# A change to a kernel

A Trainium2 kernel in raw Bass. Each change is traced through the code before it is run; then its result is given, and at the end why.

## The inputs

From the reference program:

~~~python
D_MODEL = 2048
BATCH = 1
SEQ = 256
DEPTH = 2
HEAD_DIM = 128
A_HEADS = 8
A_WIDTH = A_HEADS * HEAD_DIM
DILATED_BRANCHES = ((128, 1), (512, 4), (2048, 16))
A_QBLOCK = 128
B_WIDTH = D_MODEL - A_WIDTH
B_GROUP = 16
B_GROUPS = B_WIDTH // B_GROUP
B_STATE = 64
DT_MIN = 1e-3
DT_MAX = 1e-1
C_HEADS = D_MODEL // HEAD_DIM
C_WIDTH = C_HEADS * HEAD_DIM
GRID_W = 64
NA_ROWS_MAX = 8
NA_COLS = 16
T5_BUCKETS = 32
T5_MAX_DISTANCE = 1024
D_FF = 4 * D_MODEL
RMS_EPS = 1e-6
NEG_INF = -1e30
N_EVEN = (DEPTH + 1) // 2
N_ODD = DEPTH // 2
kernel_name = "hybrid_dilated_s5_neighbourhood_encoder"
_drawn_inputs = setup_inputs
def setup_inputs(seed: int = 0) -> dict:
    key = jax.random.key(seed)
    ks = jax.random.split(key, 22)
    f32 = jnp.float32
    nrm = lambda k, shape, sc: (jax.random.normal(k, shape, f32) * sc)
    lam_im_init = jnp.pi * jnp.arange(B_STATE, dtype=f32)
    return {
        "x": nrm(ks[0], (BATCH, SEQ, D_MODEL), 1.0),
        "t5_bias": nrm(ks[1], (T5_BUCKETS, A_HEADS), 0.5),
        "ab_w_in": nrm(ks[2], (N_EVEN, D_MODEL, 3 * A_WIDTH + B_WIDTH), D_MODEL ** -0.5),
        "ab_w_out": nrm(ks[3], (N_EVEN, A_WIDTH + B_WIDTH, D_MODEL), (A_WIDTH + B_WIDTH) ** -0.5),
        "s5_lam_re": -0.5 + nrm(ks[4], (N_EVEN, 2, B_GROUPS, B_STATE), 0.01),
        "s5_lam_im": lam_im_init + nrm(ks[5], (N_EVEN, 2, B_GROUPS, B_STATE), 0.01),
        "s5_log_step": jax.random.uniform(ks[6], (N_EVEN, 2, B_GROUPS), f32,
                                          minval=math.log(DT_MIN), maxval=math.log(DT_MAX)),
        "s5_b_re": nrm(ks[7], (N_EVEN, B_GROUPS, B_STATE, B_GROUP), (2 * B_GROUP) ** -0.5),
        "s5_b_im": nrm(ks[8], (N_EVEN, B_GROUPS, B_STATE, B_GROUP), (2 * B_GROUP) ** -0.5),
        "s5_c_re": nrm(ks[9], (N_EVEN, 2, B_GROUPS, B_GROUP, B_STATE), (2 * B_STATE) ** -0.5),
        "s5_c_im": nrm(ks[10], (N_EVEN, 2, B_GROUPS, B_GROUP, B_STATE), (2 * B_STATE) ** -0.5),
        "s5_d": nrm(ks[11], (N_EVEN, B_WIDTH), 1.0),
        "s5_w_glu": nrm(ks[12], (N_EVEN, B_WIDTH, B_WIDTH), B_WIDTH ** -0.5),
        "c_w_qkv": nrm(ks[13], (N_ODD, D_MODEL, 3 * C_WIDTH), D_MODEL ** -0.5),
        "c_w_out": nrm(ks[14], (N_ODD, C_WIDTH, D_MODEL), C_WIDTH ** -0.5),
        "c_rpb": nrm(ks[15], (N_ODD, C_HEADS, 2 * NA_ROWS_MAX - 1, 2 * NA_COLS - 1), 0.5),
        "norm_mix": 1.0 + nrm(ks[16], (DEPTH, D_MODEL), 0.02),
        "norm_mlp": 1.0 + nrm(ks[17], (DEPTH, D_MODEL), 0.02),
        "mlp_w1": nrm(ks[18], (DEPTH, D_MODEL, D_FF), D_MODEL ** -0.5),
        "mlp_w2": nrm(ks[19], (DEPTH, D_FF, D_MODEL), D_FF ** -0.5),
        "norm_final": 1.0 + nrm(ks[20], (D_MODEL,), 0.02),
    }
def setup_inputs(seed=0):
    import zlib
    import numpy as np
    out = dict(_drawn_inputs(seed))
    spreads = {}
    factors = {'s5_lam_re': 8.0,
     's5_b_re': 3.516,
     's5_b_im': 3.508,
     's5_c_re': 3.501,
     's5_c_im': 3.49,
     'norm_mix': 6.109,
     'norm_final': 2.842}
    for name, (base, spread) in spreads.items():
        noise = np.random.default_rng([zlib.crc32(name.encode()), seed]).standard_normal(out[name].shape)
        drawn = base * np.exp(spread * noise) if base else spread * noise
        out[name] = __import__('jax').numpy.asarray(drawn.astype(out[name].dtype))
    for name, factor in factors.items():
        out[name] = (out[name] * factor).astype(out[name].dtype)
    return out
~~~

## The kernel

This version passes the check below. Parts that the changes do not touch are left out, as marked.

~~~python
from contextlib import ExitStack
import numpy as np
import concourse.bass as bass
from concourse import mybir
F32 = mybir.dt.float32
F32R = mybir.dt.float32r
ALU = mybir.AluOpType
ACT = mybir.ActivationFunctionType
AX_X = mybir.AxisListType.X
P = 128
D = 2048
T = 256
# ... lines 13 to 17 left out
QUARTER = FF // 4
# ... lines 19 to 22 left out
NT = 8
# ... lines 24 to 26 left out
QP = NPAIR // NQ
# ... lines 28 to 34 left out
RPB_PAD = 127
EPS = 1e-6
NEG = -1e30
SCALE = 1.0 / float(np.sqrt(HD))
BLK = 256
SUBK = 4
MAGIC = 12582912.0
TWO_PI = 2.0 * np.pi
C1 = 6.28125
C2 = float(np.round((TWO_PI - C1) * 2.0**20) / 2.0**20)
C3 = float(np.float32(TWO_PI - C1 - C2))
GELU_A = 0.044715
GELU_B = float(np.sqrt(2.0 / np.pi))
# ... lines 48 to 54 stand in the diff
J_QKV1 = J_MLP0 + 64
J_OUT1 = J_QKV1 + 24
J_MLP1 = J_OUT1 + 8
# ... lines 58 to 67 stand in the diff
    for _b in range(4):
        RING[_name + (_b,)] = len(RING)
RING_ALL = len(RING)
LAM, ARG, POWERS = 2, 3, 54
# ... lines 72 to 79 stand in the diff
    return o[:, h, part, :] if isinstance(h, int) else o[:, bass.ds(h, 1), part, :].rearrange("p o t -> p (o t)")
def build(nc, ins, out):
    ctx = ExitStack()
    KB = 1024
    arena = (nc.sbuf_base + 31) // 32 * 32
    def at(name, shape, off, dt=F32):
        return nc.alloc_sbuf_tensor_at(name, shape, dt, offset=arena + int(off))
    with ctx:
        def sem(name):
            return ctx.enter_context(nc.semaphore(name))
        raw = at("raw", [P, 4, SUBK, BLK], 0)
        whl = at("whl", [P, 4, SUBK, 2, BLK], 16 * KB, F32R)
        xf = at("xf", [P, KT, T], 16 * KB)
# ... lines 93 to 123 left out
        unat = at("unat", [P, NT, LC, NC], U0 + 64 * KB)
# ... lines 125 to 134 left out
        u = at("u", [P, NT, T], U0 + 96 * KB)
# ... lines 136 to 143 left out
        inner = at("inner", [P, NT, T], U0 + 54 * KB)
        o_b = at("o_b", [P, NT, 2, T], U0 + 64 * KB, F32R)
# ... lines 146 to 178 left out
        hi_done = sem("hi_done")
        lo_done = sem("lo_done")
        xf_done = sem("xf_done")
        subs_used = sem("subs_used")
# ... lines 183 to 211 left out
        gelu_square, gelu_in, gelu_tanh, gelu_out = sem("gelu_square"), sem("gelu_in"), sem("gelu_tanh"), sem("gelu_out")
        y_hi, y_split = sem("y_hi"), sem("y_split")
# ... lines 214 to 229 left out
        def mlp_stream(layer, j0):
            w1, w2 = ins["mlp_w1"][layer], ins["mlp_w2"][layer]
            for qu in range(4):
                cols = slice(QUARTER * qu, QUARTER * (qu + 1))
                yield (j0 + 16 * qu, 8, w1[:, cols])
                yield (j0 + 16 * qu + 8, 8, w2[cols, :])
# ... lines 236 to 240 left out
        def _(sp):
            def load_bias_c(h, b):
                for r in range(ROWS):
                    skew = bass.AP(tensor=rpb_dram.tensor, offset=(3 - r) * RPB_PAD + GRID_W - 1,
                                   ap=[[7 * RPB_PAD, HC], [HC * 7 * RPB_PAD - 1, GRID_W], [RPB_PAD, ROWS], [1, GRID_W]])
                    src = skew[bass.ds(h, 1)].rearrange("o p r c -> (o p) r c")
                    dst = bias_c[GRID_W * (r % 2):GRID_W * (r % 2 + 1), b, r // 2, :]
                    sp.dma_start(dst.rearrange("p (r c) -> p r c", r=ROWS), src).then_inc(bias_in[b], 16)
            def load_b():
                for i, name in enumerate(("s5_b_re", "s5_b_im")):
                    for d in range(2):
                        sp.dma_start(bn[NG * i:NG * (i + 1), d], ins[name][0]).then_inc(b_in, 16)
            def load_c():
                for i, name in enumerate(("s5_c_re", "s5_c_im")):
                    for d in range(2):
# ... lines 256 to 262 stand in the diff
            def load_first(n):
                j, s = n // 4, n % 4
                w = w_in[:, 3 * AW:4 * AW] if j < J_Q else w_in[:, 0:3 * AW]
                c = j if j < J_Q else j - J_Q
                raw_slot(n)
                sp.dma_start(raw[:, s], w.rearrange("(k p) n -> p k n", p=P)[:, SUBK * s:SUBK * (s + 1), c * BLK:(c + 1) * BLK]) \
                    .then_inc(raw_in[s], 16)
            def load_glu(g):
                raw_slot(4 * J_GLU + g)
                src = w_glu.rearrange("(k p) n -> p k n", p=P)[:, SUBK * (g % 2):SUBK * (g % 2 + 1), g // 2 * BLK:(g // 2 + 1) * BLK]
                sp.dma_start(raw[:, g % 4], src).then_inc(raw_in[g % 4], 16)
            def store_u(jb):
# ... lines 275 to 319 left out
            def load_x_again(tt):
                if tt == 0:
                    sp.wait_ge(round_mm, NROUND)
                else:
                    sp.wait_ge(gelu_out, NT)
# ... lines 325 to 333 left out
            for n in range(4 * J_GLU + 8):
                if n < 4 * J_GLU:
                    load_first(n)
                else:
                    load_glu(n - 4 * J_GLU)
# ... lines 339 to 362 left out
            for j0, n, w in STREAM:
                wk = w.rearrange("(k p) n -> p k n", p=P)
                if j0 == J_QKV1:
                    sp.wait_ge(rpb_out, 16 * 4)
                    with sp.Fori(0, n // 6) as i:
                        for p in range(24):
# ... lines 369 to 373 left out
                            sp.wait_ge(lo_done, i * 24 + split_subs(4 * j0 + p - 3))
                            src = wk[:, SUBK * s:SUBK * (s + 1),
                                     bass.ds(i * (2 * BLK) + (block % 3 * D + block // 3 * BLK), BLK)]
                            sp.dma_start(raw[:, s], src).then_inc(raw_in[s], 16)
# ... lines 378 to 383 left out
                with sp.Fori(0, n // 2) as i:
                    for p in range(8):
                        sp.wait_ge(lo_done, i * 8 + split_subs(4 * j0 + p - 3))
                        s = p % 4
                        src = wk[:, SUBK * s:SUBK * (s + 1), bass.ds(i * (2 * BLK) + p // 4 * BLK, BLK)]
                        sp.dma_start(raw[:, s], src).then_inc(raw_in[s], 16)
# ... lines 390 to 433 left out
        def _(a):
# ... lines 435 to 439 left out
            a.dma_start(grow[64:80, :], ins["norm_final"].rearrange("(k p) -> k p", p=P)).then_inc(gain_in, 16)
            a.wait_ge(dn_zero, 1)
            a.dma_start(dn[:, :, 0:CH], ins["s5_d"][0].rearrange("(g q c) -> g q c", q=4, c=CH)).then_inc(d_in, 16)
            a.wait_ge(step_in, 32)
            nc.scalar.activation(step[:], step[:], ACT.Exp).then_inc(par_exp, 1)
            a.wait_ge(ones_set, 2)
            for tt in range(2):
                a.wait_ge(x_in[tt], 16)
                nc.scalar.activation(xn[:, tt], xin[:, tt], ACT.Square, accum_out=tok[:, tt:tt + 1]).then_inc(tok_sq, 1)
            a.wait_ge(tok_sq, 2)
            nc.scalar.activation(tok[:, 0:2], tok[:, 0:2], ACT.Sqrt, bias=eps_c, scale=1.0 / D).then_inc(tok_std, 1)
            a.wait_ge(par_step, ARG)
# ... lines 452 to 462 stand in the diff
                t = tile0(j0 + jb) + (0 if glu_group is None else 2 * glu_group)
                a.wait_ge(subs_used, i * 8 + done)
                for n in range(2):
                    if t + n >= 2 * J_GLU + 2:
                        a.wait_ge(tiles_out, i * 4 + (t + n - 1))
                    nc.scalar.activation(half[:, n], psum[:, banks + n, T:2 * T], ACT.Copy).then_inc(half_done, 1)
            def block_step(i, j0, jb, last=False):
                high(i, j0, jb, 3)
                if not last:
                    for s in range(3):
                        high(i, j0, jb + 1, s)
                take_halves(i, j0, jb)
            def residual_blocks(j0, n, gains, first=0):
                for b in range(first, 8):
                    high(0, j0 + b, 0, 3)
                    for s in range(3):
                        high(0, j0 + b + 1, 0, s)
# ... lines 480 to 482 left out
            def input_high(n, gains, tiles):
                for kt in tiles:
                    a.wait_ge(x_ready, X_BEFORE[n] + kt + 1)
                    nc.scalar.activation(act[:, kt, 0, :], x[:, kt], ACT.Copy,
                                         scale=gcol[:, gains + kt:gains + kt + 1]).then_inc(act_hi, 1)
            def rms(n):
                a.wait_ge(norm_mm, n)
                nc.scalar.activation(rstd[:], psum[:, 7, 0:T], ACT.Sqrt, bias=eps_c, scale=1.0 / D).then_inc(norm_std, 1)
                if n == 2:
                    nc.scalar.activation(tok[:, 0:2], psum[:, 7, T:T + 2], ACT.Sqrt, bias=eps_c,
                                         scale=1.0 / D).then_inc(tok_std, 1)
            def mlp(n, j0, gains, next_gains=None):
                high(0, j0, 0, 3)
                input_high(n, gains, (KT - 2, KT - 1))
                for s in range(3):
                    high(0, j0, 1, s)
# ... lines 499 to 515 left out
            for s in range(3):
                high(0, 0, 0, s)
            for kt in range(KT):
# ... lines 519 to 521 left out
                nc.scalar.activation(act[:, kt, 0, :], psum[:, 4 + kt // 2 % 4, kt % 2 * T:(kt % 2 + 1) * T], ACT.Copy,
                                     scale=gcol[:, kt:kt + 1]).then_inc(act_hi, 1)
            high(0, 0, 0, 3)
# ... lines 525 to 530 left out
            def take_transposed(dst, n):
                nc.scalar.activation(dst, ring(n).rearrange("p (c i g) -> p c i g", c=4, i=2), ACT.Copy).then_inc(ring_ev, 1)
# ... lines 533 to 536 left out
            def take_t5():
                bank = ring(RING["T5", 0])
                nc.scalar.activation(t5sb[:], bank, ACT.Copy).then_inc(ring_ev, 1)
            def take_w(q, b):
                p = QP * q + 2 * b
                nc.scalar.activation(wv[:, p:p + 2].rearrange("p q i s -> p (q i s)"), ring(RING["W", q, b]),
                                     ACT.Copy).then_inc(ring_ev, 1)
            def take_in(q, b):
                p, bank = QP * q + 2 * b, ring(RING["IN", q, b])
                nc.scalar.activation(wv[0:NST, p:p + 2].rearrange("p q i s -> p (q i s)"), bank[0:NST], ACT.Copy)
                back = wv[NST:P, p:p + 2].rearrange("p q i (g s) -> p (q i g) s", g=2)
                nc.scalar.activation(back, bank[NST:P].rearrange("p (q s) -> p q s", s=NC)[:, :, ::-1], ACT.Copy).then_inc(ring_ev, 1)
            def power_tables():
                a.wait_ge(par_step, POWERS)
                fwd, bwd = slice(0, NST), slice(NST, P)
                nc.scalar.activation(aw[fwd], ptab[fwd, :, 1, ::-1], ACT.Copy).then_inc(aw_done, 1)
                nc.scalar.activation(aw[bwd], ptab[bwd, :, 1], ACT.Copy).then_inc(aw_done, 1)
                for k, sign in ((0, 1.0), (1, -1.0)):
                    nc.scalar.activation(af[fwd, k], ptab[fwd, k, 0], ACT.Copy, scale=sign).then_inc(af_done, 1)
                    nc.scalar.activation(af[bwd, k], ptab[bwd, k, 0, ::-1], ACT.Copy, scale=sign).then_inc(af_done, 1)
            def take_kernel(r):
# ... lines 558 to 560 left out
                nc.scalar.activation(dst[:, :, 0:LC - 1], bwd[:, :, 0:LC - 1], ACT.Copy).then_inc(k_ev, 1)
                nc.scalar.activation(dst[:, :, LC:LAGS], fwd[:, :, 1:LC], ACT.Copy).then_inc(k_ev, 1)
            def take_round(r):
# ... lines 564 to 569 left out
                nc.scalar.activation(y2[:, :, NC - 1:NC], fwd[:, :, NC - 1:NC], ACT.Copy).then_inc(y_back, 1)
                nc.scalar.activation(y2[:, :, 0:NC - 1], bwd[:, :, NC - 2::-1], ACT.Copy).then_inc(y_back, 1)
            def take_tiles(j):
                a.wait_ge(subs_used, 4 * (j + 1))
# ... lines 574 to 579 left out
                for n in range(2):
# ... lines 581 to 588 left out
                    nc.scalar.activation(dst, src, ACT.Copy).then_inc(tiles_out, 1)
            def after(j, s):
# ... lines 591 to 596 left out
                    if s in (1, 2):
                        take_c(2 * s - 2)
                        take_c(2 * s - 1)
                    if s == 3:
                        take_t5()
                for b in range(2):
                    if 2 <= j <= 5 and s < 2:
                        take_w(j - 2, 2 * s + b)
                    if 3 <= j <= 5 and s >= 2:
                        take_in(j - 3, 2 * (s - 2) + b)
                    if j == 6 and s < 2:
                        take_in(3, 2 * s + b)
# ... lines 609 to 615 stand in the diff
                    after(j, s)
                take_tiles(j)
# ... lines 618 to 627 stand in the diff
                    skew = bass.AP(tensor=t5_dram.tensor, offset=h * 512 + 255 - P * qt, ap=[[HA * 512 - 1, P], [1, T]])
                    a.dma_start(bias_a[:, h % 2, qt, :], skew).then_inc(bias_in[h % 2], 16)
            def exps(hh, b, ss, sums):
                a.wait_ge(sc_max, hh + 1)
                for qt in range(2):
                    extra = {"accum_out": stat[:, b, 1, qt:qt + 1]} if sums else {}
                    nc.scalar.activation(ss[:, b, qt], ss[:, b, qt], ACT.Exp,
                                         bias=stat[:, b, 0, qt:qt + 1], **extra).then_inc(exp_done, 1)
            def probs_high(hh, b, pt):
                a.wait_ge(pt_tr, hh + 1)
                if not (isinstance(hh, int) and hh < 2):
                    a.wait_ge(pv_mm, hh - 1)
                nc.scalar.activation(pt[:, b, :, 0, :], psum[:, 6 + b].rearrange("p (k t) -> p k t", k=2),
                                     ACT.Copy).then_inc(pt_hi, 1)
            def out_high(hh, b, dst):
                a.wait_ge(pv_mm, hh + 1)
                nc.scalar.activation(dst, psum[:, 6 + b, 0:T], ACT.Copy).then_inc(o_hi, 1)
            def probs_back(h):
# ... lines 646 to 648 left out
                nc.scalar.activation(pt_a[:, h % 2], psum[:, 6 + h % 2].rearrange("p (k t) -> p k t", k=2),
                                     ACT.Copy).then_inc(pt_ready, 1)
            load_bias_a(0)
            load_bias_a(1)
            exps(0, 0, ss_a, True)
            def scale_probs(h):
                a.wait_ge(inv_done, h + 1)
                for qt in range(2):
                    nc.scalar.activation(ss_a[:, h % 2, qt], ss_a[:, h % 2, qt], ACT.Copy,
                                         scale=stat[:, h % 2, 2, qt:qt + 1]).then_inc(prob_done, 1)
            def gelu_tanhs(t0):
                for t in (t0, t0 + 1):
                    a.wait_ge(gelu_in, t + 1)
                    nc.scalar.activation(inner[:, t], inner[:, t], ACT.Tanh, scale=GELU_A * GELU_B).then_inc(gelu_tanh, 1)
            scale_probs(0)
            gelu_tanhs(0)
            def y_high(t0):
                for t in (t0, t0 + 1):
                    a.wait_ge(gelu_out, t + 1)
                    nc.scalar.activation(act[:, NT + t, 0, :], u[:, t], ACT.Copy, scale=0.5).then_inc(y_hi, 1)
            for g in range(9):
                splits = HEAD_SPLITS[g]
                early = len(splits) // 2
                if g in (1, 3):
                    take_tiles(J_HEADS + g // 2)
                for n in splits[:early]:
                    high(0, n // 4, 0, n % 4)
                if g < HA:
                    probs_back(g)
                if g + 1 < HA:
                    exps(g + 1, (g + 1) % 2, ss_a, True)
                if g >= 1:
                    out_high(g - 1, (g - 1) % 2, o_s[:, g - 1, 0, :])
                if g + 1 < HA:
                    scale_probs(g + 1)
# ... lines 684 to 689 left out
                for n in splits[early:]:
                    high(0, n // 4, 0, n % 4)
                m = 2 * (g - 4)
                if 4 <= g < 8:
                    take_halves(0, J_GLU + m // 4, 0, glu_group=m // 2 % 2)
# ... lines 695 to 697 left out
                if 4 <= g < 8:
                    for f in (m, m + 1):
                        a.wait_ge(tiles_out, tile0(J_GLU) + f + 1)
                        nc.scalar.activation(ysum[:, f % 2], ysum[:, f % 2], ACT.Tanh, scale=0.5).then_inc(glu_tanh, 1)
            for f in range(NT):
                a.wait_ge(glu_out, f + 1)
                nc.scalar.activation(o_b[:, f, 0, :].rearrange("p (i j) -> p j i", j=LC),
                                     u[:, f].rearrange("p (j i) -> p j i", j=LC), ACT.Copy, scale=0.25).then_inc(ob_hi, 1)
            high(0, J_OUT0, 0, 3)
            for s in range(4):
                for g in (2 * s, 2 * s + 1):
                    a.wait_ge(x_tr, g + 1)
                    nc.scalar.activation(x[:, 2 * g:2 * g + 2].rearrange("p k t -> p (k t)"), psum[:, 4 + g % 4, :],
                                         ACT.Copy).then_inc(x_ready, 2)
                if s < 3:
                    high(0, J_OUT0, 1, s)
# ... lines 714 to 721 left out
            def qkv_blocks(turn, first=False):
                t3 = turn * 3
                for jb in range(6):
                    pair, kind = jb // 3, jb % 3
                    high(t3, J_QKV1, jb, 3)
                    if first and jb == 0:
                        input_high(2, 16, (KT - 2, KT - 1))
                    for k in range(3):
                        high(t3, J_QKV1, jb + 1, k)
# ... lines 731 to 744 left out
            high(0, J_OUT1, 0, 3)
            for s in range(3):
                high(0, J_OUT1, 1, s)
# ... lines 748 to 756 left out
            nc.scalar.activation(tok[:, 0:2], psum[:, 3, 0:2], ACT.Sqrt, bias=eps_c, scale=1.0 / D).then_inc(tok_std, 1)
            a.wait_ge(tok_inv, 3)
            for g in range(0, 8, 2):
                a.wait_ge(fin_tr, g + 1)
                nc.scalar.activation(outs[:, g], psum[:, (4 + g) % 8, :], ACT.Copy, scale=tok[:, 2:3]) \
                    .then_inc(fin_ev[0], 1)
        @block.vector
        def _(v):
            def ts(dst, src, c0, c1, op0=ALU.mult, op1=ALU.add):
                return nc.vector.tensor_scalar(dst, src, c0, c1, op0, op1)
            def tt(dst, s0, s1, op):
                return nc.vector.tensor_tensor(dst, s0, s1, op)
            def stt(dst, s0, c, s1, op0, op1):
                return nc.vector.scalar_tensor_tensor(out=dst, in0=s0, scalar=c, in1=s1, op0=op0, op1=op1)
# ... lines 771 to 775 left out
            def scale(dst, src, c, op=ALU.mult):
                return nc.vector.tensor_scalar(dst, src, c, None, op)
            R = [prm[:, k] for k in range(16)]
            def angles():
                v.wait_ge(lam_tr, 1)
                par_link(scale(R[0], psum[:, 2, 0:NG], -1e-4, ALU.min))
# ... lines 782 to 787 left out
                par_link(scale(R[4], R[4], MAGIC, ALU.subtract))
                par_link(stt(R[5], R[4], -C1, R[2], ALU.mult, ALU.add))
                par_link(stt(R[5], R[4], -C2, R[5], ALU.mult, ALU.add))
                par_link(stt(R[5], R[4], -C3, R[5], ALU.mult, ALU.add))
                par_link(scale(R[5], R[5], 0.25))
                par_link(tt(R[6], R[5], R[5], ALU.mult))
            def sines():
                par_link(scale(R[7], R[6], 1.0 / 362880))
                for c in (-1.0 / 5040, 1.0 / 120, -1.0 / 6):
                    par_link(stt(R[7], R[7], c, R[6], ALU.add, ALU.mult))
                par_link(stt(R[7], R[7], 1.0, R[5], ALU.add, ALU.mult))
                par_link(scale(R[8], R[6], -1.0 / 3628800))
                for c in (1.0 / 40320, -1.0 / 720, 1.0 / 24, -0.5):
                    par_link(stt(R[8], R[8], c, R[6], ALU.add, ALU.mult))
                par_link(scale(R[8], R[8], 1.0, ALU.add))
                for s_, c_, s2, c2 in ((7, 8, 11, 8), (11, 8, 13, 14)):
                    par_link(stt(R[s2], R[s_], 2.0, R[c_], ALU.mult, ALU.mult))
                    par_link(stt(R[12], R[s_], -2.0, R[s_], ALU.mult, ALU.mult))
                    par_link(scale(R[c2], R[12], 1.0, ALU.add))
            def roots():
# ... lines 808 to 815 left out
                par_link(stt(R[9], ar, 1.0, R[0], ALU.subtract, ALU.mult))
# ... lines 817 to 819 left out
                par_link(stt(R[9], ar, 1.0, R[1], ALU.subtract, ALU.mult))
                par_link(tt(R[10], ai, R[0], ALU.mult))
                par_link(tt(R[10], R[10], R[9], ALU.subtract))
                par_link(tt(zi, R[10], R[15], ALU.mult))
            def powers():
                def times(n, t0, t1):
                    xr, xi = ptab[:, 0, :, 0:n], ptab[:, 1, :, 0:n]
                    br, bi = [ptab[:, k, 1, n - 1].unsqueeze(1).unsqueeze(1).to_broadcast([P, 2, n, NG]) for k in range(2)]
                    par_link(tt(t0, xr, br, ALU.mult))
                    par_link(tt(t1, xi, bi, ALU.mult))
                    par_link(tt(ptab[:, 0, :, n:2 * n], t0, t1, ALU.subtract))
                    par_link(tt(t0, xr, bi, ALU.mult))
                    par_link(tt(t1, xi, br, ALU.mult))
                    par_link(tt(ptab[:, 1, :, n:2 * n], t0, t1, ALU.add))
                for n in (1, 2):
                    t0, t1 = [prm[:, 4 + 4 * k:4 + 4 * k + 2 * n].rearrange("p (k n) g -> p k n g", k=2) for k in range(2)]
                    times(n, t0, t1)
# ... lines 837 to 844 stand in the diff
                v.wait_ge(half_done, i * 4 + (t + n + 1 - 2 * J_GLU))
                tt(dst, psum[:, banks + n, 0:T], half[:, n], ALU.add).then_inc(tiles_out, 1)
                return i * 4 + (t + n + 1)
            def store(dst_of):
                def evac(i, j0, jb):
                    for n in range(2):
                        tile_sum(i, j0, jb, n, dst_of(i, j0, jb, n))
                return evac
            def residual(x0):
                def evac(i, j0, jb):
                    v.wait_ge(x_ready, i * 4 + (x0 + 2 * jb))
                    for n in range(2):
# ... lines 857 to 862 left out
            def squared_relu(h0):
                def evac(i, j0, jb):
# ... lines 865 to 867 left out
                    if not (isinstance(i, int) and i * 4 + h0 + 2 * jb == 0):
# ... lines 869 to 875 left out
                    for n in range(2):
                        v.wait_ge(relu_scaled, at_[n])
                        stt(hsq[:, n], ysum[:, n], 0.0, hsq[:, n], ALU.max, ALU.mult).then_inc(relu_sq, 1)
# ... lines 879 to 881 left out
                    for n in range(2):
                        v.wait_ge(hid_hi, at_[n])
                        tt(dst(n, 1), hsq[:, n], dst(n, 0).bitcast(F32), ALU.subtract).then_inc(hid_ready, 1)
                return evac
            def block_step(i, j0, jb, evac, last=False):
                low(i, j0, jb, 3)
                if not last:
                    for s in range(3):
                        low(i, j0, jb + 1, s)
# ... lines 891 to 898 left out
            def input_low(n, gains, tiles):
                for kt in tiles:
                    v.wait_ge(act_hi, KT * n + kt + 1)
                    stt(act[:, kt, 1, :], x[:, kt], gcol[:, gains + kt:gains + kt + 1],
                        act[:, kt, 0, :].bitcast(F32), ALU.mult, ALU.subtract).then_inc(act_ready, 1)
            def residual_blocks(j0, x0, n, gains, first=0):
                evac = residual(x0)
                for b in range(first, 8):
                    i, jb = b // 2, b % 2
                    low(i, j0, jb, 3)
                    for s in range(3):
                        low(i, j0, jb + 1, s)
# ... lines 911 to 938 left out
            for s in range(3):
                low(0, 0, 0, s)
            v.wait_ge(g_ready, 1)
            for kt in range(KT):
                v.wait_ge(act_hi, 2 * (kt // 2 + 1))
                stt(act[:, kt, 1, :], psum[:, 4 + kt // 2 % 4, kt % 2 * T:(kt % 2 + 1) * T], gcol[:, kt:kt + 1],
                    act[:, kt, 0, :].bitcast(F32), ALU.mult, ALU.subtract).then_inc(act_ready, 1)
            low(0, 0, 0, 3)
# ... lines 947 to 951 left out
            def in_weights(q, part):
# ... lines 953 to 964 left out
                tt(w, w, tmpd[:], ALU.add if part else ALU.subtract).then_inc(w_done, 1)
            def out_weights(k):
# ... lines 967 to 982 left out
                if k >= 4:
# ... lines 984 to 987 left out
                    else:
                        made = tt(here, here, tmpf[:], ALU.subtract)
# ... lines 990 to 1029 left out
                        out_weights(k)
                if (j, s) in SCAN_FIRST:
                    k = SCAN_SLOTS.index((j, s)) + 1
                    end = SCAN_FIRST[SCAN_SLOTS[k] if k < len(SCAN_SLOTS) else None]
                    for n in range(SCAN_FIRST[j, s], end):
                        scan(n)
                if (j, s) == (9, 0):
                    kernel_diagonal(0)
                if (j, s) == (10, 1):
                    kernel_diagonal(1)
            def whole_input():
                v.wait_ge(subs_used, 4 * (J_NAT0 - 1) + 2)
                for m in range(4):
# ... lines 1043 to 1057 stand in the diff
                    v.wait_ge(bias_masked, hh + (1 - HA))
                else:
                    v.wait_ge(bias_in[b], 32 * (hh // 2 + 1))
                if not (isinstance(hh, int) and hh < 2):
                    v.wait_ge(pt_tr, hh - 1)
                stt(ss[:, b].rearrange("p q t -> p (q t)"), psum[:, 4 + b, :], SCALE,
                    bias[:, b].rearrange("p q t -> p (q t)"), ALU.mult, ALU.add).then_inc(sc_sum, 1)
                v.wait_ge(sc_sum, hh + 1)
                nc.vector.tensor_reduce(stat[:, b, 0], ss[:, b], AX_X, ALU.max, negate=True).then_inc(sc_max, 1)
            def inverse_sums(hh, b):
                v.wait_ge(exp_done, hh * 2 + 2)
                nc.vector.reciprocal(stat[:, b, 2], stat[:, b, 1]).then_inc(inv_done, 1)
            def probs(hh, b, ss):
# ... lines 1071 to 1075 left out
            def probs_low(hh, b, pt):
                v.wait_ge(pt_hi, hh + (1 - HA))
                tt(pt[:, b, :, 1, :], psum[:, 6 + b].rearrange("p (k t) -> p k t", k=2),
                   pt[:, b, :, 0, :].bitcast(F32), ALU.subtract).then_inc(pt_ready, 1)
            def out_low(hh, b, dst, high_half):
                v.wait_ge(o_hi, hh + 1)
                tt(dst, psum[:, 6 + b, 0:T], high_half.bitcast(F32), ALU.subtract).then_inc(o_ready, 1)
            def gelu_inner(t):
                v.wait_ge(y_in[t // 2], 16)
                if t == 0:
                    v.wait_ge(round_mm, NROUND)
                tt(inner[:, t], u[:, t], u[:, t], ALU.mult).then_inc(gelu_square, 1)
                v.wait_ge(gelu_square, t + 1)
                stt(inner[:, t], inner[:, t], 1.0 / GELU_A, u[:, t], ALU.add, ALU.mult).then_inc(gelu_in, 1)
            def gelu_end(t):
                v.wait_ge(gelu_tanh, t + 1)
                stt(u[:, t], inner[:, t], 1.0, u[:, t], ALU.add, ALU.mult).then_inc(gelu_out, 1)
            def gelu_low(t):
                v.wait_ge(y_hi, t + 1)
                stt(act[:, NT + t, 1, :], u[:, t], 0.5, act[:, NT + t, 0, :].bitcast(F32), ALU.mult, ALU.subtract) \
                    .then_inc(y_split, 1)
            scores(0, 0, ss_a, bias_a, False)
            inverse_sums(0, 0)
            gelu_inner(0)
            gelu_inner(1)
            for g in range(9):
                splits = HEAD_SPLITS[g]
                early = len(splits) // 2
                m = 2 * (g - 4)
                if g == 3:
                    gelu_end(6)
                    gelu_end(7)
                for n in splits[:early]:
                    low(0, n // 4, 0, n % 4)
                if g + 1 < HA:
                    scores(g + 1, (g + 1) % 2, ss_a, bias_a, False)
# ... lines 1112 to 1125 left out
                for n in splits[early:]:
                    low(0, n // 4, 0, n % 4)
                if 4 <= g < 8:
                    if m:
                        v.wait_ge(glu_out, m)
                    for n in range(2):
                        tile_sum(0, J_GLU + m // 4, 0, n, ysum[:, n], glu_group=m // 2 % 2)
                if 4 <= g < 8:
                    for f in (m, m + 1):
                        v.wait_ge(glu_tanh, f + 1)
                        stt(u[:, f], ysum[:, f % 2], 1.0, u[:, f], ALU.add, ALU.mult).then_inc(glu_out, 1)
            for f in range(NT):
                v.wait_ge(ob_hi, f + 1)
                now = [o_b[:, f, k, :].rearrange("p (i j) -> p j i", j=LC) for k in range(2)]
                stt(now[1], u[:, f].rearrange("p (j i) -> p j i", j=LC), 0.25, now[0].bitcast(F32), ALU.mult, ALU.subtract) \
                    .then_inc(ob_ready, 1)
            residual_blocks(J_OUT0, 16, 1, 32)
            def mlp(n, j0, gains, x0, h0, next_gains=None):
                evac = squared_relu(h0)
                low(0, j0, 0, 3)
                input_low(n, gains, (KT - 2, KT - 1))
                for s in range(3):
                    low(0, j0, 1, s)
# ... lines 1149 to 1164 left out
            def split_store(turn, jb):
# ... lines 1166 to 1169 left out
                if not (isinstance(turn, int) and jb == 0):
# ... lines 1171 to 1183 left out
                for n in range(2):
                    v.wait_ge(qkv_hi, at_[n])
                    tt(dst(n, 1), ysum[:, n], dst(n, 0).bitcast(F32), ALU.subtract).then_inc(qkv_ready, 1)
# ... lines 1187 to 1190 left out
            def qkv_blocks(turn, first=False):
                t3 = turn * 3
                for jb in range(6):
                    pair, kind = jb // 3, jb % 3
                    head = [turn * 4 + (HA + 2 * pair + b) for b in range(2)]
                    low(t3, J_QKV1, jb, 3)
                    if first and jb == 0:
                        input_low(2, 16, (KT - 2, KT - 1))
                    for k in range(3):
                        low(t3, J_QKV1, jb + 1, k)
# ... lines 1201 to 1216 left out
            low(0, J_OUT1, 0, 3)
            for s in range(3):
                low(0, J_OUT1, 1, s)
# ... lines 1220 to 1239 left out
        def _(pe):
# ... lines 1241 to 1250 left out
                    pe.wait_ge(act_ready, 2 * (g - 3))
                for k in range(2):
                    for tt_ in range(2):
                        last = pe.transpose(psum[:, 4 + g % 4, k * T + tt_ * P:k * T + (tt_ + 1) * P],
                                            xn[:, tt_, (2 * g + k) * P:(2 * g + k + 1) * P], ident[:])
                last.then_inc(xn_tr, 1)
            def norm(n):
                pe.wait_ge(ssum_done, KT * n)
                if n == 2:
                    for tt_ in range(2):
                        pe.matmul(psum[:, 7, T + tt_:T + tt_ + 1], ssum[:, tt_ * P:(tt_ + 1) * P], ones[:, 0:1],
                                  start=True, stop=True)
# ... lines 1263 to 1273 stand in the diff
                        pe.wait_ge(xf_done, s + 1)
                else:
                    pe.wait_ge(lo_done, i * 8 + split_subs(4 * (j0 + jb) + s + 1))
                for k in range(SUBK):
                    kt = SUBK * s + k
                    if native:
                        for n in range(2):
                            cols = slice(n * P, (n + 1) * P)
                            w, m = (xf[:, kt, cols], raw[:, s, k, :]) if token_major else (raw[:, s, k, cols], xf[:, kt])
                            last = pe.matmul(psum[:, banks + n, 0:T], w, m, start=(kt == 0), stop=(kt == KT - 1),
                                             skip_group_check=True)
                        continue
                    ready(kt)
                    first, final = kt == 0, kt == KT - 1
                    tile = operand(kt)
# ... lines 1289 to 1305 stand in the diff
                                last = pe.matmul(bank[:, 0:T], w, m, start=(first and c == 0), stop=(final and c == 2),
                                                 skip_group_check=True)
                            continue
                        pe.matmul(bank, *big, start=first, stop=False, skip_group_check=True)
                        last = pe.matmul(bank[:, 0:T], *little, start=False, stop=final, skip_group_check=True)
                last.then_inc(subs_used, 1)
            def block_mm(i, j0, jb, operand, ready, token_major=False, joined=False, between=None):
                for s in range(4):
                    sub_mm(i, j0, jb, s, operand, ready, token_major, joined)
                    if between:
                        between(s)
            def from_act(kt):
# ... lines 1318 to 1342 left out
            def by_group(natural, n, loaded):
                bank = ring(n)
                pe.wait_ge(*loaded)
                for c in range(4):
                    last = pe.transpose(psum[:, bank, c * P:(c + 1) * P], natural(c), ident[:])
# ... lines 1348 to 1356 left out
            def t5_table():
                bank = ring(RING["T5", 0])
                pe.wait_ge(t5_in, 32)
                pe.wait_ge(t5_rep, 1)
                pe.matmul(psum[:, bank, :], t5rep[:], onehot[:], start=True, stop=True).then_inc(ring_tr, 1)
            def transpose_w(q, b):
                bank = ring(RING["W", q, b])
                pe.wait_ge(w_done, 2 * (q + 1))
                for pp in range(2):
                    for i in range(2):
                        g0 = 2 * (2 * b + pp)
                        last = pe.transpose(psum[:, bank, (2 * pp + i) * P:(2 * pp + i + 1) * P],
                                            wst[:, q % 2, i, g0:g0 + 2].rearrange("p g j c -> p (g j c)"), ident[:])
                last.then_inc(ring_tr, 1)
            def chunk_inputs(q, b):
                bank = ring(RING["IN", q, b])
                pe.wait_ge(ring_ev, RING["W", q, b] + 1)
                pe.wait_ge(u_in[q], 128)
                for pp in range(2):
                    p = QP * q + 2 * b + pp
                    for i in range(2):
                        last = pe.matmul(psum[:, bank, (2 * pp + i) * P:(2 * pp + i + 1) * P], wv[:, p, i, :],
# ... lines 1379 to 1395 left out
            def after(j, s):
# ... lines 1397 to 1417 left out
                if j == J_HEADS - 1:
# ... lines 1419 to 1444 left out
            for j in range(J_HEADS):
# ... lines 1446 to 1453 left out
            def scores(hh, b, q, k):
                if not (isinstance(hh, int) and hh < 2):
# ... lines 1456 to 1460 left out
            def transposes(hh, b, ss):
                pe.wait_ge(prob_done, hh * 2 + 2)
                if not (isinstance(hh, int) and hh < 2):
# ... lines 1464 to 1477 left out
                    pe.wait_ge(sc_sum, h - 1)
                for qt in range(2):
                    last = pe.matmul(psum[:, 4 + h % 2, qt * T:(qt + 1) * T], qk_a[:, 0, h, qt * P:(qt + 1) * P],
                                     qk_a[:, 1, h], start=True, stop=True, skip_group_check=True)
                last.then_inc(sc_mm, 1)
            def output_a(h):
                pe.wait_ge(tiles_out, 2 * (J_V + h // 2 + 1))
                pe.wait_ge(pt_ready, h + 1)
                for kt in range(2):
                    last = pe.matmul(psum[:, 6 + h % 2, 0:T], v_a[:, kt, h * HD:(h + 1) * HD], pt_a[:, h % 2, kt],
                                     start=(kt == 0), stop=(kt == 1), skip_group_check=True)
                last.then_inc(pv_mm, 1)
# ... lines 1490 to 1496 stand in the diff
                for k in range(SUBK):
                    kt = SUBK * (s % 2) + k
                    pe.wait_ge(y_split, kt + 1)
# ... lines 1500 to 1508 stand in the diff
                sub_mm(0, J_HEADS + k // 4, 0, k % 4, from_act, nothing, token_major=True, joined=True)
            v_sub(0)
            pe.wait_ge(y2_done, NROUND)
            scores_a(0)
            for g in range(HA):
                for n in HEAD_SUBS[g]:
                    if n < 4 * J_GLU:
                        v_sub(n - 4 * J_HEADS)
                    else:
                        glu_sub(n - 4 * J_GLU)
                if g + 1 < HA:
                    scores_a(g + 1)
# ... lines 1521 to 1568 left out
            def outputs_c(turn, slot, back):
                pe.wait_ge(qkv_ready, turn * 12 + (6 * back + 6))
                for b in range(2):
                    output(turn * 4 + (HA + 2 * back + b), b,
                           lambda kt, part: v_c[:, slot, kt, part, b * HD:(b + 1) * HD], pt_c)
# ... lines 1574 to 1618 left out
def shape_constants():
# ... lines 1620 to 1630 left out
    big = 8 + (np.log(nf / np.float32(8)) / np.float32(np.log(1024 / 8)) * np.float32(8)).astype(np.int32)
    bucket = np.where(d > 0, 16, 0) + np.where(n < 8, n, np.minimum(big, 15))
# ... lines 1633 to 1651 left out
~~~

## The check

Each version is built for the chip and then run in the instruction-level simulator with its race detector on. The run must end, and the outputs must be finite and agree with the reference within bounds. A version can fail by a data race, a semaphore race, a deadlock, NaN or inf, wrong values, a read of memory that it has not written, or a refusal by the build. The simulator fills memory that was never written with NaN and refuses most reads of bytes that still belong to an earlier tile.

## Change 1, to the kernel above

~~~diff
--- before.py
+++ after.py
@@ -48,7 +48,8 @@
 J_U = 0
 J_Q, J_K, J_V = 4, 8, 12
 J_HEADS = 14
-J_NAT0, J_NAT1 = 8, 16
+J_NAT0 = 8
+N_NAT0, N_NAT1 = 4 * J_NAT0, 4 * 13 + 2
 J_GLU = 16
 J_OUT0 = J_GLU + 2
 J_MLP0 = J_OUT0 + 8
@@ -58,10 +59,10 @@
 J_END = J_MLP1 + 64
 def tile0(j):
     return 2 * j + 2 * min(max(j - J_GLU, 0), 2)
-def whl_slot(j, s):
-    return s if j < J_NAT1 else (s + 2) % 4
+def unsplit(n):
+    return N_NAT0 <= n < N_NAT1
 def split_subs(n):
-    return n - min(max(n - 4 * J_NAT0, 0), 4 * (J_NAT1 - J_NAT0))
+    return n - min(max(n - N_NAT0, 0), N_NAT1 - N_NAT0)
 X_BEFORE = [0, 16, 80, 96, 160]
 RING = {("B", k): k for k in range(4)} | {("C", k): 4 + k for k in range(4)} | {("T5", 0): 8}
 for _name in (("W", 0), ("W", 1), ("IN", 0), ("W", 2), ("IN", 1), ("W", 3), ("IN", 2), ("IN", 3)):
@@ -72,8 +73,7 @@
 FA_ALL = 12
 SCAN_SLOTS = [(j, s) for j in range(6, 13) for s in range(4)][3:]
 SCAN_FIRST = {slot: 1 + k * (NC - 1) // len(SCAN_SLOTS) for k, slot in enumerate(SCAN_SLOTS + [None])}
-HEAD_SPLITS = [(), (), (4 * J_GLU,), (4 * J_GLU + 1, 4 * J_GLU + 2, 4 * J_GLU + 3)]
-HEAD_SPLITS += [(4 * J_GLU + 2 * g + 4, 4 * J_GLU + 2 * g + 5) for g in range(3)] + [(4 * J_GLU + 10,), ()]
+HEAD_SPLITS = [(4 * J_HEADS + 2 * g + 4, 4 * J_HEADS + 2 * g + 5) for g in range(7)] + [(4 * J_GLU + 10,), ()]
 HEAD_SUBS = [(4 * J_HEADS + 2 * g + 1, 4 * J_HEADS + 2 * g + 2) for g in range(3)] + [(4 * J_HEADS + 7,)]
 HEAD_SUBS += [(4 * J_GLU + 2 * g, 4 * J_GLU + 2 * g + 1) for g in range(4)] + [()]
 def at_head(o, h, part):
@@ -256,7 +256,7 @@
                         sp.dma_start(cn[NG * i:NG * (i + 1), :, d, :], ins[name][0, d]).then_inc(c_in, 16)
             def raw_slot(n):
                 if n >= 4:
-                    if J_NAT0 <= (n - 4) // 4 < J_NAT1:
+                    if unsplit(n - 4):
                         sp.wait_ge(subs_used, n - 3)
                     else:
                         sp.wait_ge(lo_done, split_subs(n - 3))
@@ -452,11 +452,11 @@
             nc.scalar.activation(prm[:, 3], prm[:, 3], ACT.Exp).then_inc(par_exp, 1)
             def high(i, j0, jb, s):
                 a.wait_ge(raw_in[s], i * 32 + 16 * (j0 + jb + 1))
-                if j0 + jb == J_NAT1 and s >= 2:
-                    a.wait_ge(subs_used, 4 * J_NAT1)
+                if isinstance(i, int) and i == 0 and N_NAT1 <= 4 * (j0 + jb) + s < N_NAT1 + 4:
+                    a.wait_ge(subs_used, N_NAT1)
                 elif not (isinstance(i, int) and j0 + 2 * i + jb == 0):
                     a.wait_ge(subs_used, i * 8 + (4 * (j0 + jb) + s - 3))
-                nc.scalar.activation(whl[:, whl_slot(j0 + jb, s), :, 0, :], raw[:, s], ACT.Copy).then_inc(hi_done, 1)
+                nc.scalar.activation(whl[:, s, :, 0, :], raw[:, s], ACT.Copy).then_inc(hi_done, 1)
             def take_halves(i, j0, jb, glu_group=None):
                 banks = 2 * ((j0 + jb) % 2 if glu_group is None else glu_group)
                 done = 4 * (j0 + jb) + (4 if glu_group is None else 2 * glu_group + 2)
@@ -609,7 +609,7 @@
                 if j in (8, 9) and s == 3:
                     take_kernel(j - 8)
             for j in range(J_HEADS - 1):
-                native = J_NAT0 <= j + 1 < J_NAT1
+                native = j + 1 >= J_NAT0
                 for s in range(3):
                     if not native:
                         high(0, j + 1, 0, s)
@@ -618,10 +618,14 @@
                 if not native:
                     high(0, j + 1, 0, 3)
                 after(j, 3)
+            high(0, J_HEADS - 1, 0, 2)
+            high(0, J_HEADS - 1, 0, 3)
             for r in range(3):
                 take_round(r)
+                high(0, J_HEADS, 0, r)
             take_tiles(J_HEADS - 1)
             take_round(3)
+            high(0, J_HEADS, 0, 3)
             a.wait_ge(t5_out, 16 * P // 16)
             def load_bias_a(h):
                 for qt in range(2):
@@ -837,8 +841,7 @@
                 assert par_chain[0] == POWERS, par_chain[0]
             def low(i, j0, jb, s):
                 v.wait_ge(hi_done, i * 8 + split_subs(4 * (j0 + jb) + s + 1))
-                slot = whl_slot(j0 + jb, s)
-                tt(whl[:, slot, :, 1, :], raw[:, s], whl[:, slot, :, 0, :].bitcast(F32), ALU.subtract).then_inc(lo_done, 1)
+                tt(whl[:, s, :, 1, :], raw[:, s], whl[:, s, :, 0, :].bitcast(F32), ALU.subtract).then_inc(lo_done, 1)
             def tile_sum(i, j0, jb, n, dst, glu_group=None):
                 banks = 2 * ((j0 + jb) % 2 if glu_group is None else glu_group)
                 t = tile0(j0 + jb) + (0 if glu_group is None else 2 * glu_group)
@@ -1043,15 +1046,18 @@
                     tiles = slice(SUBK * m, SUBK * (m + 1))
                     tt(xf[:, tiles], act[:, tiles, 0].bitcast(F32), act[:, tiles, 1].bitcast(F32), ALU.add).then_inc(xf_done, 1)
             for j in range(J_HEADS - 1):
-                native = J_NAT0 <= j + 1 < J_NAT1
+                native = j + 1 >= J_NAT0
                 for s in range(4):
                     if j + 1 == J_NAT0 and s == 0:
                         whole_input()
                     if not native:
                         low(0, j + 1, 0, s)
                     after(j, s)
+            low(0, J_HEADS - 1, 0, 2)
+            low(0, J_HEADS - 1, 0, 3)
             for r in range(NROUND):
                 round_sum(r)
+                low(0, J_HEADS, 0, r)
             def scores(hh, b, ss, bias, masked):
                 v.wait_ge(sc_mm, hh + 1)
                 if masked:
@@ -1263,11 +1269,10 @@
                 pe.matmul(psum[:, 7, 0:T], ones[:], ssum[:], start=True, stop=True).then_inc(norm_mm, 1)
             def sub_mm(i, j0, jb, s, operand, ready, token_major=False, joined=False):
                 banks = 2 * ((j0 + jb) % 2)
-                slot = whl_slot(j0 + jb, s)
                 t = tile0(j0 + jb)
                 if s == 0 and t >= 4:
                     pe.wait_ge(tiles_out, i * 4 + (t - 2))
-                native = isinstance(i, int) and J_NAT0 <= j0 + jb < J_NAT1
+                native = isinstance(i, int) and unsplit(4 * (j0 + 2 * i + jb) + s)
                 if native:
                     pe.wait_ge(raw_in[s], 16 * (j0 + jb + 1))
                     if j0 + jb == J_NAT0:
@@ -1289,17 +1294,17 @@
                     for n in range(2):
                         cols = slice(n * P, (n + 1) * P)
                         if token_major:
-                            w_hi, w_all = whl[:, slot, k, 0, :], whl[:, slot, k, :, :].rearrange("p h t -> p (h t)")
+                            w_hi, w_all = whl[:, s, k, 0, :], whl[:, s, k, :, :].rearrange("p h t -> p (h t)")
                             big = (tile[:, 0, cols], w_all)
                             little = (tile[:, 1, cols], w_hi)
                         else:
-                            big = (whl[:, slot, k, 0, cols], tile.rearrange("p h t -> p (h t)"))
-                            little = (whl[:, slot, k, 1, cols], tile[:, 0, :])
+                            big = (whl[:, s, k, 0, cols], tile.rearrange("p h t -> p (h t)"))
+                            little = (whl[:, s, k, 1, cols], tile[:, 0, :])
                         bank = psum[:, banks + n]
                         if joined:
                             w, m = big
                             if token_major:
-                                parts = ((w, whl[:, slot, k, 0, :]), (w, whl[:, slot, k, 1, :]), little)
+                                parts = ((w, whl[:, s, k, 0, :]), (w, whl[:, s, k, 1, :]), little)
                             else:
                                 parts = ((w, tile[:, 0, :]), (w, tile[:, 1, :]), little)
                             for c, (w, m) in enumerate(parts):
@@ -1490,7 +1495,6 @@
             def glu_sub(m):
                 jb, s = m // 4, m % 4
                 half_block = s // 2
-                slot = whl_slot(J_GLU + jb, s)
                 if m >= 4 and s % 2 == 0:
                     pe.wait_ge(tiles_out, tile0(J_GLU + jb) + 2 * half_block - 2)
                 pe.wait_ge(lo_done, split_subs(4 * J_GLU + m + 1))
@@ -1500,9 +1504,9 @@
                     for n in range(2):
                         cols = slice(n * P, (n + 1) * P)
                         bank = psum[:, 2 * half_block + n]
-                        pe.matmul(bank, whl[:, slot, k, 0, cols], act[:, NT + kt].rearrange("p h t -> p (h t)"),
+                        pe.matmul(bank, whl[:, s, k, 0, cols], act[:, NT + kt].rearrange("p h t -> p (h t)"),
                                   start=(kt == 0), stop=False, skip_group_check=True)
-                        last = pe.matmul(bank[:, 0:T], whl[:, slot, k, 1, cols], act[:, NT + kt, 0, :],
+                        last = pe.matmul(bank[:, 0:T], whl[:, s, k, 1, cols], act[:, NT + kt, 0, :],
                                          start=False, stop=(kt == NT - 1), skip_group_check=True)
                 last.then_inc(subs_used, 1)
             def v_sub(k):
~~~

### Trace

1. The hunks in order.
- Constants: the unsplit range becomes subs `N_NAT0, N_NAT1` = 32..53 (before: 32..63). `whl_slot` is removed, so the slot is `s`. `split_subs(n)` = n−22 for n≥54.
- `HEAD_SPLITS`: g=0..6 get (60,61),(62,63),…,(72,73); g=7 gets (74,); g=8 is empty.
- `raw_slot`: the wait is chosen by `unsplit(n - 4)`; touches `subs_used`, `lo_done`, `raw`.
- `high`: waits `subs_used >= 54` for subs 54..57; writes `whl[:, s, :, 0, :]`.
- ScalarE loop: `native = j + 1 >= J_NAT0`; new `high` for subs 54, 55, then 56..59 among the `take_round` calls.
- `low`: slot `s`. VectorE loop: new `low` for 54, 55, and one after each `round_sum`.
- `sub_mm`: `native` per sub; slot `s`. `glu_sub`: slot `s`.

2. Counts of `hi_done` and `lo_done`. ScalarE order: subs 0..31, then 54, 55, 56, 57, 58, 59, then 60..74 in the g loop, then `high(0, J_OUT0, 0, 3)` = sub 75. Sub 54 is the 33rd split, and `split_subs(55)` = 33. Sub 59: 38 = `split_subs(60)`. Sub 75: 54 = `split_subs(76)`. VectorE gives 54, 55, then 56+r for r in `range(NROUND)`. `NROUND` is defined in lines left out; ScalarE takes rounds 0..3, which gives 56..59. The `Fori` wait `split_subs(4 * j0 + p - 3)` shifts by the same 22, so the counts agree.

3. Does `whl` overwrite `xf` while native matmuls read it? A `whl` slot is 4·2·256·4 = 8 KB, so `whl` spans 16..48 KB. `xf` is 16·256·4 = 16 KB at 16..32 KB, which is slots 0 and 1; each kt is 1 KB. Sub 54 (s=2) and 55 (s=3) write slots 2 and 3, outside `xf`. Subs 56 and 57 write slots 0 and 1. The last native sub is 53 (block 13, s=1, kt 4..7). `a.wait_ge(subs_used, N_NAT1)` needs 54 increments, so subs 0..53 are complete, since matmuls complete in program order as the Trainium skill's page "TensorE: Matmul & The Clock Gate" states. `low` follows through `hi_done`. That wait closes the overlap.

4. Slot reuse afterwards. Sub 58 (slot 2) waits `subs_used >= 55`, sub 54 done. Sub 59 waits 56. Sub 64 (slot 0) waits 61, sub 60 done. GLU sub 65 uses slot 1 in `high`, `low` and `glu_sub` alike. The previous `low` read of the slot precedes the matmul through `lo_done`, so the chain holds.

5. `raw` reuse. n=57: sub 53 is unsplit, wait `subs_used >= 54`. n=58: wait `lo_done >= split_subs(55)` = 33, which is `low` of sub 54, itself after `high` 54. n=63: `split_subs(60)` = 38. `raw_in[s]` for subs 54, 55 is 16·14; for block 14 it is 16·15. One load per slot is in flight at a time.

6. Block 13 is now mixed. Subs 52, 53 run native: `start=(kt == 0)` into `psum[:, banks + n, 0:T]`, banks 2 and 3. Subs 54, 55 (kt 8..15) take the split path. Which branch? With `joined` true, three parts accumulate into `bank[:, 0:T]` with `start=(first and c == 0)` false, and `stop` on kt 15: a correct sum. With `joined` false, `big` would also fill columns T:2T, where the bits were cleared by the start of sub 52, and `take_tiles` does a single Copy with no sum. The call for j<14 stands in lines 1446 to 1453, left out. `take_tiles(j)` serves every block 0..13 with `nc.scalar.activation(dst, src, ACT.Copy)` and no `take_halves`, including split blocks 0..7, which matches the joined form; `v_sub` passes `joined=True` explicitly. The printed lines show no fault here.

7. The operand. Split subs read `operand(kt)`, `from_act` in `v_sub`, tiles kt 0..15. Who overwrites `act`? `y_high` writes `act[:, NT + t, 0, :]` and `gelu_low` writes `act[:, NT + t, 1, :]`, that is kt 8..15. Before the change blocks 14 and 15 read `xf`, so `act` was free after `whole_input`. Now these subs read kt 8..15: 54, 55, 58, 59, 62, 63 (62: kt 8..11, 63: kt 12..15).

8. PE schedule of those subs. `v_sub(0)` = 56; g=0: 57, 58; g=1: 59, 60; g=2: 61, 62; g=3: 63; g=4: GLU 64, 65, waiting `y_split >= kt + 1`. So `y_high` must fall after subs 62 and 63 and before GLU sub 64 (kt 0..3) and 65 (kt 4..7).

9. What orders `y_high`? Its only wait is `a.wait_ge(gelu_out, t + 1)`, with no `subs_used` wait. Its call site is in lines 684 to 689, left out, between `scale_probs(g + 1)` and the late splits. `gelu_end(6)` and `gelu_end(7)` run at the top of VectorE's g=3, so `y_high(6)` comes at g≥3; the earlier `gelu_end` calls sit in lines 1112 to 1125, left out. The printed ScalarE waits give, at that point of step g: g=0, early split 60, `subs_used >= 57`; g=1, `take_tiles(14)` waits 60, early split 62 waits 59; g=2, early split 64 waits 61; g=3, `take_tiles(15)` waits `4 * 16` = 64, so sub 63 is done. A `y_high` call at g≥3 is covered by `take_tiles(15)`. A call at g≤2 would precede or race sub 62 or 63. The diff leaves the call site untouched. The g=3 placement of `take_tiles` covers the overlap for calls from g=3 on, and the call index itself is unprinted.

10. Deadlock in the round section. ScalarE: `high` 54 needs `subs_used >= 54` and the load of 54 (`raw_slot(54)`: `subs_used >= 51`). `high` 56, 57 need 54. Load 58 needs `lo_done >= 33`, done before `round_sum(0)`. `high` 58 needs PE sub 54, which needs `lo_done >= 33`. It comes after `take_round(2)`; the PE interleave of rounds with block 13 lies in `after`, left out. `high` 59 needs sub 55, already waited by `take_tiles(13)` (56). `low` 59 follows `round_sum(3)` and `take_round(3)`. PE's `y2_done >= NROUND` comes from lines not after these splits' PE consumers (57 onward). No cycle appears in the printed lines.

11. The g loop. `high` 60 at g=0 needs `v_sub(0)`, issued before `scores_a(0)`. `high` 61 needs sub 57 (PE g=0), which needs `low` 57. PE sub 60 (g=1) needs `low` 60, VectorE g=0 early. `take_tiles(14)` at g=1 needs sub 59, first in PE g=1, fed by `low` 59. `high` 63 (g=1 late) needs 60. `high` 65 (g=2) needs sub 61; `take_tiles(15)` needs sub 63, whose `low` ran at g=1. `high` 68 at g=4 needs sub 64, which needs `y_split` up to 4, from work before it. `high` 74 needs sub 70 at PE g=7. Each wait is met by earlier-issued work.

12. Operands: `whl` F32R written by Copy and subtract as before, SBUF only; no new space or bank.

13. Weighing. Counts, `raw` reuse, slot reuse and the `xf` overlap all close on quoted waits. The riskiest new access is the PE read of `act[:, 8:16]` by subs 62 and 63 against `y_high`'s write; `take_tiles(J_HEADS + g // 2)` at g=3, with `subs_used >= 64`, closes it for calls from g=3 on, and the printed lines show no earlier call. A data race remains the first alternative, a deadlock in the round section the second. The forecast is a pass.

Verdict before the run: it passes the check (chance of passing: 57 in 100).

### Result

The version failed with a data race.

~~~text
RaceCondition: Single-core race (core 0)
WRITE(act_54) without proper synchronization with prior op READ(act_54) which is PE instruction #1926, but this WRITE is only synchronized with PE instructions through #1900.
Prior Instruction I-11861 :  PE Matmult out=[dt.float32@psum_set+1024:[[4096, 128], [1, 256]]] in=[dt.float32r@whl_50_set+4352:[[8192, 128], [1, 256]], dt.float32r@act_54_set+4096:[[8192, 128], [1, 128]]] start_tensor_calc=False stop_tensor_calc=False tile_size=(128, 128) tile_position=(0, 0) 
Current Instruction I-2822 : ACT Activation wait:S[gelu_out]>=1 out=[dt.float32r@act_54_set+4096:[[8192, 128], [1, 256]]] in=[dt.float32@u_90_set:[[2048, 128], [1, 256]], 0, 0.5, 0] func=ActivationFunctionType.Copy  update:S[y_hi]++1
~~~

## Trying a fix

Step 9 names this early `y_high` overlap. `gelu_out>=1` marks t=0; offset 4096 is tile kt 8, and whl offset 4352 is slot 2, half 1. Likely reader: sub 62 (PE #1926), called at g=1. `y_high` must wait for its tiles' last `v_sub` reader.

~~~diff
--- before.py
+++ after.py
@@ -668,4 +668,5 @@
             gelu_tanhs(0)
             def y_high(t0):
+                a.wait_ge(subs_used, 4 * J_HEADS + 7 + t0 // 4)
                 for t in (t0, t0 + 1):
                     a.wait_ge(gelu_out, t + 1)
~~~

Tiles 8..11 now wait for count 63, after sub 62, and tiles 12..15 for 64, after sub 63; `gelu_low` follows through `y_hi`. At g=1 the splits of 61 and 62 precede the call, so PE can likely reach 62. The new risk is a deadlock if `y_high(4)` is called before the late split of 63 at g=1. A second hidden overlap is also possible. Chance of passing: 80 in 100.

The patched version passed the check.

The pass confirms that the wait in `y_high` orders the write after its readers and brings no deadlock in the simulator; the patched version was not run on a chip. It cures the fault: counts 63 and 64 are those of subs 62 and 63, no later than needed. It gives up the overlap of the `y_high(0)` writes with sub 62, which reads their tiles. The call of `y_high` at g=1, marked likely, rests on left-out lines; sub 62 itself is called by PE at g=2, by `HEAD_SUBS`.

## Why change 1 failed

The rule behind the message: a write must be ordered after the last reader of its bytes. Before the change sub 62 was `native` and read `xf`, so `act` was free after `whole_input` and the last subs of block 7.

A chip would be exposed too: the Trainium skill's page "Trainium Architecture — The Big Picture" says engines synchronize only through semaphores, so block 15 could be multiplied from GELU output.

The trace in hindsight. Steps 7 to 9 found the pair, and step 9 noted "no `subs_used` wait". Step 13 then closed it on an absence: "the printed lines show no earlier call". It assumed that every `y_high` call came after `take_tiles(15)` at g=3, though step 9 had called the index unprinted. The hazard should have stayed open.

Two smaller statements were inexact. Step 7's "free after `whole_input`" left out subs 30 and 31 of split block 7, since `whole_input` waits only for count 30. Step 9's bound of g≤2 is too wide for tiles 8..11: at g=2 `exps` for head 3 waits for `sc_max`, which follows `scores_a(3)` and so sub 62.

The printed staging pointed to early calls: `gelu_inner(0)`, `gelu_inner(1)` and `gelu_tanhs(0)` run before the loop, tiles go two at a time, and the last pair, `gelu_end(6)` and `gelu_end(7)`, ends at the top of g=3.

The counts of steps 2 to 5 and 11 recount correctly. The deadlock named as second alternative did not appear: the patched version keeps the round section and ends in the simulator.

To carry over. When a change gives a buffer a new or later reader, list every later writer of that buffer and find a wait, direct or through other engines, that orders it after the last reader. A writer without such a wait is an open race until a printed line orders it.
